# A change to a kernel

A Trainium2 kernel in raw Bass. Each change is traced through the code before it is run; then its result is given, and at the end why.

## The inputs

From the reference program:

~~~python
D_MODEL = 1024
BATCH = 1
SEQ = 256
DEPTH = 2
A_HEADS = 4
A_HEAD_DIM = 128
D_A = A_HEADS * A_HEAD_DIM
CHUNK = 128
B_GROUPS = 4
D_B = D_MODEL - D_A
B_CONV = 3
D_IN_AB = 2 * D_A + 3 * D_B
D_RNN = D_MODEL
LRU_HEADS = 8
LRU_HEAD_DIM = D_RNN // LRU_HEADS
C_CONV = 4
LRU_C = 8.0
N_GROUPS = 4
EXPERTS_PER_GROUP = 8
N_EXPERTS = N_GROUPS * EXPERTS_PER_GROUP
TOP_K = 2
D_EXPERT = 512
MOE_BLOCK = 128
N_EVEN = (DEPTH + 1) // 2
N_ODD = DEPTH // 2
EPS = 1e-6
POOL_WINDOWS = (2, 4, 8, 16)
POOL_GROUPS = len(POOL_WINDOWS)
POOL_GROUP_DIM = D_MODEL // 8
POOL_DIM = POOL_GROUPS * POOL_GROUP_DIM
POOL_WMAX = max(POOL_WINDOWS)
HEAD_DIM = 64
N_Q_HEADS = D_MODEL // 128
N_KV_HEADS = 2
GQA_GROUP = N_Q_HEADS // N_KV_HEADS
ATTN_DIM = N_Q_HEADS * HEAD_DIM
KV_DIM = N_KV_HEADS * HEAD_DIM
WINDOW = 128
BLOCK = 128
ROPE_THETA = 500000.0
ROT_DIM = HEAD_DIM // 4
N_BRANCHES = 2
IN_DIM = POOL_DIM + ATTN_DIM + 2 * KV_DIM + N_BRANCHES * D_MODEL
D_FF = 2816
def setup_inputs(seed=0):
    out = dict(first_inputs(seed))
    for name, value in second_inputs(seed + 1).items():
        if name != "x":
            out[name + "_2"] = value
    return out
def setup_inputs(seed=0):
    import zlib
    import numpy as np
    out = dict(_drawn_inputs(seed))
    spreads = {}
    factors = {'c_b_a': 8.0,
     'c_b_x': 5.849,
     'moe_b_rg': 4.089,
     'q_norm_2': 8.0,
     'k_norm_2': 8.0,
     'sinks_2': 46.118}
    for name, (base, spread) in spreads.items():
        noise = np.random.default_rng([zlib.crc32(name.encode()), seed]).standard_normal(out[name].shape)
        drawn = base * np.exp(spread * noise) if base else spread * noise
        out[name] = __import__('jax').numpy.asarray(drawn.astype(out[name].dtype))
    for name, factor in factors.items():
        out[name] = (out[name] * factor).astype(out[name].dtype)
    return out
~~~

## The kernel

This version passes the check below. Parts that the changes do not touch are left out, as marked.

~~~python
import numpy as np
import concourse.bass as bass
from concourse import mybir
from concourse.alu_op_type import AluOpType as ALU
F32 = mybir.dt.float32
I32 = mybir.dt.int32
BF16 = mybir.dt.bfloat16
F32R = mybir.dt.float32r
ACTF = mybir.ActivationFunctionType
X = mybir.AxisListType.X
P = 128
D = 1024
KD = D // P
T = 256
TT = T // P
# ... lines 16 to 20 left out
D_EXP = 512
# ... lines 22 to 39 left out
EXP_F = KD * D_EXP
WORK_F = 8912
SCRATCH_F = 10080
def constant_table():
# ... lines 44 to 46 left out
    parts.append(("before", (i[:, None] < i[None, :]) * 1.0))
# ... lines 48 to 78 left out
def dense_chunks():
# ... lines 80 to 99 left out
    for l in range(2):
        for s, w in ((f"f1{l}", "w_ffn1"), (f"m{l}", None), (f"f2{l}", "w_ffn2")):
            if w:
# ... lines 103 to 105 left out
                continue
# ... lines 107 to 112 left out
class Signal:
# ... lines 114 to 116 left out
    def up(self, *event):
        self.n += self.step
        self.at[event] = self.n
        return self.sem
    def value(self, event):
        return self.step if self.known is None else self.known[event]
class Waiting:
    def __init__(self, e):
        self.e, self.seen = e, {}
    def wait_ge(self, signal, *event):
        value = signal.value(event)
        if self.seen.get(signal.name, 0) < value:
            self.seen[signal.name] = value
            self.e.wait_ge(signal.sem, value)
def build(nc, a, out, known):
    G, V, S, TE = nc.gpsimd, nc.vector, nc.scalar, nc.tensor
    PE, ACT, DVE, POOL, SP = (Waiting(e) for e in (nc.tensor, nc.scalar, nc.vector, nc.gpsimd, nc.sync))
# ... lines 134 to 139 left out
    products = signal("products")
    rounded = signal("rounded")
    acted = signal("acted")
    remainder = signal("remainder")
    vec = signal("vec")
# ... lines 145 to 168 left out
    xflat, _ = place("xT", KD * T)
    hflat, _ = place("hT", KD * T)
    xT, hT = k_view(xflat, T), k_view(hflat, T)
# ... lines 172 to 174 left out
    both = [place(n, KD)[0] for n in ("gain_both", "gain_squared")]
# ... lines 176 to 198 left out
    ps = nc.alloc_psum_tensor("ps", [P, 8, 512], F32)
    bank = [ps[:, b, :] for b in range(8)]
# ... lines 201 to 244 left out
    U, L = N_HEADS, T + EDGE
# ... lines 246 to 259 left out
    sq = of_tokens(p1)
# ... lines 261 to 265 left out
    squares_of_moe = view(work, EXP_F, KD)
    y_halves = [k_view(place(f"y_{h}", KD * T, F32R, work_at + 4 * j * KD * T)[0], T) for j, h in enumerate(("hi", "lo"))]
    ms = small_q[:, 0:TT * U].rearrange("p (a u) -> p a u", a=TT)
# ... lines 269 to 278 left out
    AS_LOADED = [key for key, _, split in chunks
# ... lines 280 to 291 left out
    STAGES = ["ab", "moe0", "lru", "moe1", "f10", "m0", "f20", "f11", "m1", "f21"]
    LATER = STAGES[4:]
    AS_COLUMNS = ("ab", "m0", "m1")
    ROUTED = {"moe0": 0, "moe1": 1}
    before = dict(zip(STAGES, ["in"] + STAGES))
    GAIN = {"ab": small_of("norm_mix_g", 0, KD), "moe0": small_of("norm_ffn_g", 0, KD),
            "lru": small_of("norm_mix_g", KD, KD), "moe1": small_of("norm_ffn_g", KD, KD)}
    for l in range(2):
        GAIN[f"f1{l}"] = small_of("ln_ffn1_2", l * KD, KD)
        GAIN[f"m{l}"] = small_of("ln_mix_2", l * KD, KD)
        GAIN[f"f2{l}"] = small_of("ln_ffn2_2", l * KD, KD)
    GAIN["f10"] = both[0]
    FINAL = small_of("norm_final_g")
    def after_of(s):
        return STAGES[STAGES.index(s) + 1] if s != STAGES[-1] else None
# ... lines 307 to 311 left out
    def x_event(s, q):
        p = before[s]
# ... lines 314 to 318 left out
    def seq(ins, *event):
        ins.then_inc(vec.up(*event), 1)
        DVE.e.wait_ge(vec.sem, vec.n)
        DVE.seen[vec.name] = vec.n
    def pool_seq(ins, *event):
        ins.then_inc(pooled.up(*event), 1)
# ... lines 325 to 334 left out
    def places(l):
# ... lines 336 to 346 left out
        last, after = {}, []
        for n, where in enumerate(taken):
            after.append(last.get(where))
            last[where] = n
        return taken, after, last
    PLACES = [places(l) for l in range(2)]
    def matrix_event(l, pr, s):
        ring, i = PLACES[l][0][pr * RING + s]
        at = {"a": 0, "b": 3, "x": 6, "w": 9}[ring] + i
        return (expert_ring + extra + further_places)[at], (matrix_loaded + extra_loaded + further_loaded)[at]
    FURTHER = [expert_ring[0:3] + expert_ring[4:6] + [extra[EXTRA[l][1][0] // 2]] for l in range(2)]
    def read_by(l, n):
        pr, s = divmod(n, RING)
        return ("gu", l, pr, s // 2) if s < 4 else ("down", l, pr)
    def last_of(l, *where):
        return read_by(l, PLACES[l][2][where])
    PT_BANK = (0, 1, 4, 5, 6, 7)
    BRANCH_BANK = ((2, 3, 0, 1), (4, 5, 6, 7))
    def pe_program(_):
        emptied = [()] * 8
        def claim(b, *by):
            if emptied[b]:
                PE.wait_ge(*emptied[b])
            emptied[b] = by
        def keep_awake(n, b):
            if emptied[b]:
                PE.wait_ge(*emptied[b])
            for _ in range(n):
                mm(bank[b], zeros[:, 0:P], zeros[:, :], start=True, stop=True)
        def triple(o, w, x, start, stop, **kw):
            mm(o, w[0], x[0], start=start, stop=False, **kw)
            mm(o, w[0], x[1], start=False, stop=False, **kw)
            return mm(o, w[1], x[0], start=False, stop=stop, **kw)
        def square_mean(s, b):
            claim(b, acted, "rms", s)
# ... lines 382 to 385 left out
                for tt in range(TT):
                    for j in range(2):
                        ins = mm(bank[b][:, T + tt:T + tt + 1], square_sum[:, j * T + tt * P:j * T + (tt + 1) * P],
                                 C("mean")[:, 0:1], start=j == 0, stop=j == 1)
            if s == "f10":
                PE.wait_ge(vec, "final_sum")
                ins = mm(bank[b][:, T:2 * T], C("mean"), final_sum, start=True, stop=True)
            ins.then_inc(products.up("ms", s), 1)
        def tile_products(key, b, ready, x=h_halves, ks=range(KD)):
            w = weights(key)
            for f in range(2):
                PE.wait_ge(remainder, key, f)
                for n, k in enumerate(ks):
                    PE.wait_ge(*ready(k))
                    ins = triple(bank[b][:, f * T:(f + 1) * T], [v[:, f, k, :] for v in w],
                                 [v[:, k, :] for v in x], n == 0, n == KD - 1)
                ins.then_inc(products.up(key, f), 1)
        def token_products(key, b, s):
            w = weights(key)
            PE.wait_ge(remainder, key, 1)
            for tt in range(TT):
                for k in range(KD):
                    PE.wait_ge(remainder, "h", s, k)
                    ins = triple(bank[b][:, tt * CHUNK:(tt + 1) * CHUNK],
                                 [h[:, k, tt * P:(tt + 1) * P] for h in h_halves],
                                 [v[:, :, k, :] for v in w], k == 0, k == KD - 1)
            ins.then_inc(products.up(key, 1), 1)
        def h_of(s):
            return lambda k: (remainder, "h", s, k)
        def project(s, first, ready, ks=range(KD), x=h_halves):
            after = after_of(s)
            for j in range(4):
                claim(1 + j, vec, "x", s, j)
                if (s, first + j) in AS_LOADED:
                    as_loaded((s, first + j), 1 + j, lambda k: (vec, "gy", k // 2), lru_gate)
                else:
                    tile_products((s, first + j), 1 + j, ready, x, ks=ks)
                if j and after in ROUTED:
                    logits(after, j - 1)
            if after in ROUTED:
                sums_of_tokens(after, 3)
                logits(after, 3)
        def logits(s, q):
            l, n = ROUTED[s], N_GROUPS + N_EXP
            if q == 0:
                PE.wait_ge(routers_loaded, "routers")
                claim(6, vec, "lg", l)
                claim(7, vec, "lg", l)
            if q == 2:
                sums_of_tokens(s, 2)
            for k in (2 * q, 2 * q + 1):
                PE.wait_ge(vec, "h", s, k)
                for tt in range(TT):
                    ins = mm(bank[6 + tt][:, 0:n], hT[:, k, tt * P:(tt + 1) * P], w_route[l][:, k, :],
                             start=k == 0, stop=k == KD - 1)
            if q == 3:
                ins.then_inc(products.up("route", l), 1)
        def sums_of_tokens(s, q):
            if q == 2:
# ... lines 445 to 459 stand in the diff
            claim(1, acted, "v", 0)
            first_token_products(("ab", 0), 1)
            claim(2, acted, "v", 1)
            token_products(("ab", 1), 2, "ab")
            PE.wait_ge(consts_loaded)
            square_mean("ab", 0)
            out_of = [("us", 0), ("us", 1), ("gc", 0), ("gc", 1), ("gx", 0), ("gx", 1), ("yb", 0), ("yb", 1)]
            for j, b in enumerate((3, 4, 5, 6, 7, 1, 3, 4)):
                claim(b, vec, *out_of[j])
                tile_products(("ab", 2 + j), b, h_of("ab"))
                if j == 1:
                    PE.wait_ge(vec, "ws", NA - 1)
                    claim(2, acted, "wsT")
# ... lines 473 to 475 left out
                if j == 6:
                    PE.wait_ge(vec, "ln", 1)
                    claim(0, vec, "ya", 1)
                    claim(2, vec, "ya", 3)
# ... lines 480 to 485 left out
        def lru():
            wa, wx = (k_view(slot(("lru", n))[:, 0:KD * P], P) for n in ("c_w_a", "c_w_x"))
            def gates(g):
                for m in range(2):
                    claim(2 + m, acted, "tanh", g, m)
# ... lines 491 to 495 left out
            for j, b in enumerate((0, 1, 2, 0)):
                claim(b, vec, "xr_in", j)
                if j:
                    tile_products(("lru", j), b, h_of("lru"))
# ... lines 500 to 505 left out
            for j in range(4):
                if j < 2:
                    gates(j)
                elif j == 2:
                    gates(2)
                    gates(3)
                claim(4 + j, vec, "scaled_gate", j)
                tile_products(("lru", 4 + j), 4 + j, h_of("lru"))
            project("lru", 8, lambda k: (remainder, "gy", k // 2))
        def as_loaded(key, b, ready, x):
            w = k_view(slot(key), CHUNK)
            PE.wait_ge(dense_loaded[place_of[key]], *key)
            for f in range(2):
                for k in range(KD):
                    PE.wait_ge(*ready(k))
# ... lines 521 to 533 left out
        def moe(l):
            s = f"moe{l}"
            for b in range(4):
                claim(1 + b, acted, "h_tok", l, b)
                for j in range(4):
                    i = 4 * b + j
                    ins = TE.transpose(bank[1 + b][:, j * P:(j + 1) * P],
                                       hT[:, i % KD, (i // KD) * P:(i // KD + 1) * P], C("ident"))
                ins.then_inc(products.up("h_tok", s, b), 1)
            PE.wait_ge(vec, "chosen", l)
            claim(7, vec, "ranked", l)
            b7 = bank[7]
            mm(b7[:, 0:N_EXP], C("before"), chosen[:, 0, :], start=True, stop=True)
            mm(b7[:, N_EXP:2 * N_EXP], C("ones"), chosen[:, 0, :], start=True, stop=False)
            mm(b7[:, N_EXP:2 * N_EXP], C("before"), chosen[:, 1, :], start=False, stop=True)
# ... lines 549 to 565 left out
        def gate_up(pr, m, matrix, ks=range(KD)):
            half = D_EXP // 2
            for k in ks:
                for x in range(2):
                    w = k_view(matrix[x], D_EXP)
                    for hf in range(2):
                        c = (2 * x + hf) * CAP
                        ins = mm(bank[2 + pr][c:c + CAP, m * half:(m + 1) * half],
                                 xs[:, k, (2 * pr + x) * CAP:(2 * pr + x + 1) * CAP],
                                 w[:, k, hf * half:(hf + 1) * half], start=k == 0, stop=k == KD - 1)
# ... lines 576 to 595 left out
        def quad(l, qd):
            PE.wait_ge(vec, "pick", l, qd)
            claim(0, acted, "xs", l, qd)
            gather(0).then_inc(products.up("gather", l, qd, 0), 1)
            claim(1, vec, "xs", l, qd)
            gather(1).then_inc(products.up("gather", l, qd, 1), 1)
            PE.wait_ge(acted, "xs", l, qd)
            for pr in range(2):
                claim(2 + pr, vec, "hid", l, qd, pr)
                for m in range(2):
                    if 2 * qd + pr == LAST_PAIR and m == 1:
                        last_up(l, pr)
                        continue
                    matrix = []
                    for x in range(2):
                        where, event = matrix_event(l, 2 * qd + pr, 2 * m + x)
                        PE.wait_ge(event, l, 2 * qd + pr, 2 * m + x)
                        matrix.append(where)
                    if pr + m == 0:
                        for i in range(PARTS):
# ... lines 616 to 620 left out
                            elif qd == 0:
                                ins.then_inc(products.up("gu", l, 0, 0, i), 1)
                        claim(5, acted, "spread", l, qd)
                        PE.wait_ge(vec, "pick_g", l, qd)
                        transposes(5, pick_g).then_inc(products.up("pickT", l, qd), 1)
                        continue
                    gate_up(pr, m, matrix).then_inc(products.up("gu", l, 2 * qd + pr, m), 1)
                PE.wait_ge(vec, "hid", l, qd, pr)
                claim(4, vec, "hidT", l, qd, pr)
                transposes(4, hid[pr]).then_inc(products.up("hidT", l, qd, pr), 1)
                PE.wait_ge(vec, "hidT", l, qd, pr)
                if pr == 0:
                    claim(6, acted, "y", l, qd)
                    claim(7, vec, "y", l, qd)
                if 2 * qd + pr == LAST_PAIR:
                    last_down(l, pr)
                    continue
                matrix = []
                for x in range(2):
                    where, event = matrix_event(l, 2 * qd + pr, 4 + x)
                    PE.wait_ge(event, l, 2 * qd + pr, 4 + x)
# ... lines 642 to 646 left out
            for q, b in enumerate((5, 0, 1, 4)):
                claim(b, vec, "mx", l, qd, q)
# ... lines 649 to 695 left out
        def ffn(s):
            def gate_up_of(g):
                claim(2 * (g % 2), vec, "gate", s, g)
                if (s, "g", g) in AS_LOADED:
                    first_products(s, 2 * (g % 2))
                else:
                    tile_products((s, "g", g), 2 * (g % 2), h_of(s))
                claim(2 * (g % 2) + 1, vec, "up", s, g)
                tile_products((s, "u", g), 2 * (g % 2) + 1, h_of(s))
                if g == 0:
                    square_mean(s, 3)
            def down(g):
# ... lines 708 to 715 left out
                for n, (f, k) in enumerate(steps):
                    PE.wait_ge(remainder, key, f)
                    ins = triple(bank[4 + k // 2][:, (k % 2) * T:(k % 2 + 1) * T], [v[:, f, k, :] for v in w],
# ... lines 719 to 721 left out
                    elif not last and k == KD - 1:
                        ins.then_inc(products.up(key, f), 1)
            gate_up_of(0)
            for q in range(4):
                claim(4 + q, vec, "x", s, q)
# ... lines 727 to 730 left out
        def mix(l):
            s = f"m{l}"
            for j in range(13):
                b = 1 + j if j < 3 else 6 + j % 2
                if j < 3:
                    claim(b, acted, "qkv", s, j)
# ... lines 737 to 739 left out
                else:
                    claim(b, vec, *(("u", s, j) if j < 5 else ("scaled", s, j)))
                    tile_products((s, j), b, h_of(s))
                if j == 7:
                    PE.wait_ge(vec, "rope", s)
                    for tt in range(TT):
                        for j0, j1 in ((0, 4), (4, 5)):
                            bq = 1 + 2 * tt + j0 // 4
                            claim(bq, acted, "qkT", s, tt, j0)
# ... lines 749 to 752 left out
                if j == 8:
                    PE.wait_ge(acted, "qkT", s, 1, 4)
                    for b in range(6):
                        claim(b, vec, "score", s, *((1, b) if b < 4 else (0, b - 4)))
# ... lines 757 to 764 left out
                if j == 11:
# ... lines 766 to 768 left out
                    for b in range(2):
                        claim(b, vec, "poolY", s, 2 * b + 1)
# ... lines 771 to 779 left out
            for b in range(6):
                claim(PT_BANK[b], *((acted if b % 2 == 0 else vec), "pT", s, b))
# ... lines 782 to 791 left out
            claim(2, acted, "oT", s, 0)
            claim(3, acted, "oT", s, 1)
# ... lines 794 to 807 left out
        def branch(s, br, i):
# ... lines 809 to 813 left out
            claim(b, vec, "merge", s, br, i)
# ... lines 815 to 829 left out
        if key in (("ab", 0), ("ab", 1)) or (key[0][0] == "m" and key[1] in (0, 1, 2)):
# ... lines 831 to 834 left out
    def act_program(_):
# ... lines 836 to 839 left out
            probes[0] += 1
            S.activation(probe[:, :], C("eps"), function).then_inc(acted.up("probe", probes[0]), 1)
        def hi(key, halves=(0, 1)):
            ACT.wait_ge(dense_loaded[place_of[key]], *key)
            for f in halves:
                if turn[key] >= 2:
                    ACT.wait_ge(products, *used(halved[turn[key] - 2], f))
                if key[0] in ("lru", "f10"):
                    ACT.wait_ge(products, *last_of(0 if key[0] == "lru" else 1, "b", turn[key] % 2))
                S.copy(half_of(key, f, 0), tile_of(slot(key), key, f)).then_inc(rounded.up(key, f), 1)
# ... lines 850 to 855 stand in the diff
            ACT.wait_ge(*x_event(s, q))
            if s == "lru":
                ACT.wait_ge(products, *last_of(0, "b", 2))
            elif s == "f10":
                ACT.wait_ge(products, *last_of(1, "b", 2))
                ACT.wait_ge(vec, "gain_both")
            elif halves_free[s]:
                ACT.wait_ge(products, *halves_free[s])
            for k in (2 * q, 2 * q + 1):
                S.activation(h_halves[0][:, k, :], xT[:, k, :], ACTF.Copy, scale=GAIN[s][:, k:k + 1]).then_inc(
                    rounded.up("h", s, k), 1)
        def whole(s):
            for k in range(KD):
# ... lines 869 to 871 left out
                S.activation(whole_h[:, k, :], xT[:, k, :], ACTF.Copy, scale=GAIN[s][:, k:k + 1]).then_inc(
                    acted.up("whole", s, k), 1)
        def squares(s):
            if s in hT_free:
                ACT.wait_ge(*hT_free[s])
            elif s != "ab":
                ACT.wait_ge(products, "ms", before[s])
            for q in range(4):
                S.activation(pair(hT, q), pair(xT, q), ACTF.Square).then_inc(acted.up("sq", s, q), 1)
        def rms_later(s, b):
            ACT.wait_ge(products, "ms", s)
            n = T + TT if s in AS_COLUMNS else T
            S.activation(root[:, 0:n], bank[b][:, 0:n], ACTF.Sqrt, bias=C("eps")).then_inc(acted.up("rms", s), 1)
        def ab():
# ... lines 886 to 891 left out
            table(ACTF.Sqrt)
# ... lines 893 to 897 left out
            for j in range(2):
                ACT.wait_ge(products, ("ab", j), 1)
                for tt in range(TT):
                    c = slice(j * CHUNK, (j + 1) * CHUNK)
                    ins = S.activation(v_tok_ab[:, tt, c], bank[1 + j][:, tt * CHUNK:(tt + 1) * CHUNK], ACTF.Gelu_apprx_tanh,
                                       scale=of_token[:, tt:tt + 1], accum_out=ab_stat[:, 2 * tt + j:2 * tt + j + 1])
                ins.then_inc(acted.up("v", j), 1)
            for j in range(2):
                hi(("ab", 4 + j))
                ACT.wait_ge(vec, "us", j)
                S.activation(pair(ab_y, j), pair(ab_y, j), ACTF.Gelu_apprx_tanh).then_inc(acted.up("u", j), 1)
# ... lines 909 to 911 left out
            for tt in range(TT):
                ACT.wait_ge(acted, "v", 1)
                ins = S.activation(ab_cen[:, tt, :], v_tok_ab[:, tt, :], ACTF.Square, bias=ab_stat[:, 4 + tt:5 + tt],
# ... lines 915 to 918 left out
            S.activation(ab_stat[:, 8:10], ab_stat[:, 8:10], ACTF.Sqrt).then_inc(acted.up("std"), 1)
# ... lines 920 to 927 left out
        def project(s, first, ahead):
            after = after_of(s)
            for j in range(4):
                if j:
                    (gained if after in LATER else square_for_tokens)(after, j - 1)
                if j < len(ahead):
                    hi(ahead[j])
            (gained if after in LATER else square_for_tokens)(after, 3)
            if after in LATER:
                squares(after)
        def lru():
# ... lines 939 to 942 left out
            table(ACTF.Sqrt)
# ... lines 944 to 947 left out
            def first_tap(j):
                ACT.wait_ge(vec, "xr_in", j)
                for c in (2 * j, 2 * j + 1):
                    ins = S.activation(lru_xr[:, c, :], lru_pad[:, c, 0:T], ACTF.Identity, bias=small_of("c_conv_b", c, 1),
                                       scale=small_of("c_conv_w", c, 1))
                ins.then_inc(acted.up("tap", j), 1)
            def gates(g):
                for m in range(2):
                    ACT.wait_ge(products, "gate", g, m)
                    ACT.wait_ge(vec, "half_b")
                    for f in range(2):
                        h = 2 * g + f
                        ins = S.activation((lru_ra, lru_bx)[m][:, h, :], bank[2 + m][:, f * T:(f + 1) * T],
                                           ACTF.Tanh, bias=lru_cst[:, 4 + m, h:h + 1], scale=0.5)
                    ins.then_inc(acted.up("tanh", g, m), 1)
                ACT.wait_ge(acted, "tanh", g, 0)
                for h in (2 * g, 2 * g + 1):
                    less = lru_cst[:, 1, h:h + 1]
                    ins = S.activation(hT[:, h, :], lru_ra[:, h, :], ACTF.Tanh, bias=less, scale=less)
                ins.then_inc(acted.up("less", g), 1)
                ACT.wait_ge(acted, "less", g)
                for h in (2 * g, 2 * g + 1):
                    c = lru_cst[:, 0, h:h + 1]
                    ins = S.activation(lru_ra[:, h, :], lru_ra[:, h, :], ACTF.Exp, bias=c, scale=c)
# ... lines 972 to 974 left out
                S.activation(pair(lru_xr, g), pair(lru_ra, g), ACTF.Square).then_inc(acted.up("ra_squared", g), 1)
# ... lines 976 to 987 left out
            for g in range(4):
                ACT.wait_ge(vec, "factor", g)
                S.activation(pair(hT, g), pair(hT, g), ACTF.Sqrt).then_inc(acted.up("root", g), 1)
            for j in range(4):
                ACT.wait_ge(vec, "scaled_gate", j)
                S.activation(pair(lru_gate, j), pair(lru_gate, j), ACTF.Gelu_apprx_tanh).then_inc(acted.up("gelu", j), 1)
# ... lines 994 to 998 left out
        def moe(l):
            s = f"moe{l}"
            for tt in range(TT):
                ACT.wait_ge(products, "ms", s, tt)
                S.activation(root[:, T + tt:T + tt + 1], bank[5 * tt][:, 0:1], ACTF.Sqrt, bias=C("eps")).then_inc(
# ... lines 1004 to 1006 left out
            for b in range(4):
                S.activation(h_tok[:, 4 * b * P:4 * (b + 1) * P], bank[1 + b], ACTF.Copy,
                             scale=of_token[:, b // 2:b // 2 + 1]).then_inc(acted.up("h_tok", l, b), 1)
            table(ACTF.Exp)
            g = lg[:, :, 0:N_GROUPS]
            ACT.wait_ge(vec, "shifted", l)
            S.activation(g, g, ACTF.Exp).then_inc(acted.up("exp_g", l), 1)
            ACT.wait_ge(vec, "second", l)
            S.activation(gmx[:, :, 4:5], gmx[:, :, 4:5], ACTF.Exp).then_inc(acted.up("exp_e", l), 1)
            if l == 0:
                ACT.wait_ge(vec, "lam")
                S.activation(lru_cst[:, 1, :], lru_cst[:, 2, :], ACTF.Exp).then_inc(acted.up("lam"), 1)
# ... lines 1019 to 1025 left out
        def silu_of(pr):
            return S.activation(silu_g[pr], bank[2 + pr][:, 0:D_EXP // 2], ACTF.Silu)
# ... lines 1028 to 1064 left out
        def ffn(s):
# ... lines 1066 to 1072 left out
            def silu(n):
                ACT.wait_ge(vec, "gate", s, n)
                S.activation(silu_f[n % 2], silu_f[n % 2], ACTF.Silu).then_inc(acted.up("silu", s, n), 1)
# ... lines 1076 to 1096 left out
            if s != "f21":
                after = STAGES[STAGES.index(s) + 1]
                hi((after, 0) if after[0] == "m" else (after, "g", 0))
                for q in range(4):
                    gained(after, q)
                squares(after)
        def rms_final():
            ACT.wait_ge(vec, "mean_of")
            S.activation(mean_of, mean_of, ACTF.Sqrt, bias=C("eps")).then_inc(acted.up("rms_final"), 1)
        def exps(s, blk):
            nm, sk, sm = stat[:, 0:8], stat[:, 16:24], stat[:, 24:32]
            ACT.wait_ge(vec, "max", s, blk)
            for h in range(N_Q):
                S.activation(prob[blk][:, h, :], prob[blk][:, h, :], ACTF.Exp, bias=nm[:, h:h + 1],
                             accum_out=sm[:, h:h + 1])
            S.activation(sk, sk, ACTF.Exp).then_inc(acted.up("exp", s, blk), 1)
        def heads_of(s, j):
            ACT.wait_ge(products, (s, j), 1)
            for tt in range(TT):
                src = bank[1 + j][:, tt * CHUNK:(tt + 1) * CHUNK]
                if j < 2:
                    dst = qk[:, tt, 0:N_Q, :].rearrange("p (i g) c -> p i g c", g=2)[:, :, j, :]
                    ins = S.activation(dst, src.rearrange("p (i c) -> p i c", i=4), ACTF.Copy, scale=of_token[:, tt:tt + 1])
                else:
                    S.activation(qk[:, tt, N_Q:U, :].rearrange("p u c -> p (u c)"), src[:, 0:P], ACTF.Copy,
                                 scale=of_token[:, tt:tt + 1])
                    ins = S.activation(v_tok[:, tt, :], src[:, P:2 * P], ACTF.Copy, scale=of_token[:, tt:tt + 1])
            ins.then_inc(acted.up("qkv", s, j), 1)
        def mix(l):
            s = f"m{l}"
            hi((s, 1))
            for j in range(13):
# ... lines 1129 to 1138 left out
                if j >= 5:
                    c = 2 * (j - 5)
                    ACT.wait_ge(vec, "scaled", s, j)
                    S.activation(sig[:, c:c + 2, :], sig[:, c:c + 2, :], ACTF.Tanh, scale=0.5).then_inc(acted.up("sig", s, j), 1)
                if j == 3:
                    ACT.wait_ge(acted, "qkv", s, 2)
                    S.activation(sq.rearrange("p a u c -> p (a u) c"), qk.rearrange("p a u c -> p (a u) c"),
                                 ACTF.Square).then_inc(acted.up("qk_sq", s), 1)
                    mf = ms.rearrange("p a u -> p (a u)")
                    ACT.wait_ge(vec, "qk_ms", s)
                    S.activation(mf, mf, ACTF.Sqrt).then_inc(acted.up("qk_rms", s), 1)
# ... lines 1150 to 1180 left out
    def dve_program(_):
        def lo(key, halves=(0, 1)):
# ... lines 1183 to 1186 left out
        def lo_pair(event, halves, src, q):
            DVE.wait_ge(rounded, *event)
            V.tensor_tensor(pair(halves[1], q), pair(src, q), pair(halves[0], q).bitcast(F32),
                            ALU.subtract).then_inc(remainder.up(*event), 1)
        def less(s, q):
            for k in (2 * q, 2 * q + 1):
                DVE.wait_ge(rounded, "h", s, k)
                DVE.wait_ge(*x_event(s, q))
                V.scalar_tensor_tensor(h_halves[1][:, k, :], xT[:, k, :], GAIN[s][:, k:k + 1], h_halves[0][:, k, :].bitcast(F32),
                                       ALU.mult, ALU.subtract).then_inc(remainder.up("h", s, k), 1)
        def sum_squares(s):
            DVE.wait_ge(acted, "sq", s, 1)
            if s not in ("ab", "lru", "f10"):
                DVE.wait_ge(products, "ms", before[s])
            seq(V.tensor_tensor(square_sum, hflat[:, 0:2 * T], hflat[:, 2 * T:4 * T], ALU.add))
            for q in (2, 3):
                DVE.wait_ge(acted, "sq", s, q)
                seq(V.tensor_tensor(square_sum, square_sum, hflat[:, 2 * q * T:2 * (q + 1) * T], ALU.add),
                    *(("ss", s) if q == 3 else ()))
        def reciprocal_later(s):
            DVE.wait_ge(acted, "rms", s)
            n = T + TT if s in AS_COLUMNS else T
            seq(V.reciprocal(root_inverse[:, 0:n], root[:, 0:n]), "rinv", s)
        def add_to_x(s, q, b, scale):
            if s == "f10":
# ... lines 1212 to 1221 stand in the diff
                    less(after_of(s), j)
                else:
                    for k in (2 * j, 2 * j + 1):
                        DVE.wait_ge(vec, "x", s, j)
                        V.tensor_scalar(hT[:, k, :], xT[:, k, :], GAIN[after_of(s)][:, k:k + 1], None, ALU.mult).then_inc(
                            vec.up("h", after_of(s), k), 1)
        def entry():
            V.memset(zeros[:, :], 0.0).then_inc(vec.up("zeros"), 1)
            DVE.wait_ge(small_loaded)
            V.tensor_tensor(both[0], FINAL, small_of("ln_ffn1_2", 0, KD), ALU.mult).then_inc(vec.up("gain_both"), 1)
            V.tensor_tensor(both[1], FINAL, FINAL, ALU.mult).then_inc(vec.up("gain_squared"), 1)
            lambdas()
        def ab():
# ... lines 1235 to 1248 left out
            for j, b in enumerate((3, 4)):
# ... lines 1250 to 1252 left out
                if j == 0:
                    DVE.wait_ge(acted, "v", 1)
                    parts = ab_stat[:, 0:4].rearrange("p (a j) -> p a j", j=2)
                    seq(V.tensor_tensor(less_mean, parts[:, :, 0], parts[:, :, 1], ALU.add))
                    seq(V.tensor_scalar(less_mean, less_mean, -1.0 / D_A, None, ALU.mult), "less_mean")
            for j, b in enumerate((5, 6)):
                DVE.wait_ge(products, ("ab", 4 + j), 1)
                seq(V.tensor_tensor(pair(ab_acc, j), two(bank[b]), over_tiles(rinv_squared), ALU.mult), "gc", j)
                if j == 0:
                    DVE.wait_ge(acted, "var")
                    seq(V.tensor_scalar(std, ab_stat[:, 6:8], 1.0 / D_A, EPS, ALU.mult, ALU.add), "var")
# ... lines 1264 to 1266 left out
            for tt in range(TT):
                v = v_tok_ab[:, tt, :]
                V.tensor_scalar(v, v, less_mean[:, tt:tt + 1], less_std[:, tt:tt + 1], ALU.add, ALU.mult).then_inc(
                    vec.up("ln", tt), 1)
            for j, b in enumerate((7, 1)):
                DVE.wait_ge(products, ("ab", 6 + j), 1)
                seq(V.tensor_tensor(ab_gx[:, 2 * j:2 * j + 2, PAD_B:], two(bank[b]), pair(ab_acc, j), ALU.mult), "gx", j)
                for c in (2 * j, 2 * j + 1):
                    seq(V.tensor_scalar(ab_acc[:, c, :], ab_gx[:, c, 0:T], small_of("b_conv_w", c, 1), None, ALU.mult))
                    for tap in (1, 2):
                        seq(V.scalar_tensor_tensor(ab_acc[:, c, :], ab_gx[:, c, tap:tap + T],
                                                   small_of("b_conv_w", tap * NA + c, 1), ab_acc[:, c, :], ALU.mult, ALU.add))
# ... lines 1279 to 1287 left out
            for h in range(NA):
                m = bank[h // 2 * 2][:, (h % 2) * T:(h % 2 + 1) * T].rearrange("p (c t) -> p c t", c=TT)
                bias = small_of("a_ws_b", h * P, P).unsqueeze(1).to_broadcast([P, TT, P])
                seq(V.scalar_tensor_tensor(mixed[:, h, :].rearrange("p (c t) -> p c t", c=TT), m, small_of("a_ln_g", h, 1), bias,
                                           ALU.mult, ALU.add))
# ... lines 1293 to 1303 left out
        def decay():
# ... lines 1305 to 1307 left out
            seq(V.tensor_scalar(s, y, 2.0, None, ALU.add))
# ... lines 1309 to 1312 left out
            seq(V.tensor_scalar(pol, s2, 1.0 / (2 * terms + 1), 1.0 / (2 * terms - 1), ALU.mult, ALU.add))
            for n in range(terms - 2, -1, -1):
                seq(V.tensor_tensor(pol, pol, s2, ALU.mult))
                seq(V.tensor_scalar(pol, pol, 1.0 / (2 * n + 1), None, ALU.add))
            seq(V.tensor_tensor(pol, pol, s, ALU.mult))
            seq(V.tensor_scalar(s, lam, 0.0, None, ALU.min))
            seq(V.scalar_tensor_tensor(pol, pol, -2.0, s, ALU.mult, ALU.add))
# ... lines 1320 to 1323 left out
        def lru():
# ... lines 1325 to 1336 left out
            def convolve(j):
                DVE.wait_ge(acted, "tap", j)
                for tap in (1, 2, 3):
                    for c in (2 * j, 2 * j + 1):
                        if tap > 1:
                            DVE.wait_ge(vec, "conv", tap - 1, c)
                        V.scalar_tensor_tensor(lru_xr[:, c, :], lru_pad[:, c, tap:tap + T], small_of("c_conv_w", tap * KD + c, 1),
                                               lru_xr[:, c, :], ALU.mult, ALU.add).then_inc(
                                                   vec.up(*(("xr", c) if tap == 3 else ("conv", tap, c))), 1)
            def factors(g):
                DVE.wait_ge(acted, "tanh", g, 1)
                DVE.wait_ge(vec, "xr", 2 * g + 1)
                V.scalar_tensor_tensor(pair(lru_bx, g), pair(lru_bx, g), 1.0, pair(lru_xr, g), ALU.add, ALU.mult).then_inc(
                    vec.up("input", g), 1)
            def more_factors(g):
                DVE.wait_ge(acted, "ra_squared", g)
                V.scalar_tensor_tensor(pair(hT, g), pair(lru_xr, g), 1.0, pair(hT, g), ALU.add, ALU.mult).then_inc(
# ... lines 1354 to 1381 left out
            for g in range(4):
                DVE.wait_ge(acted, "root", g)
                DVE.wait_ge(vec, "input", g)
                seq(V.tensor_tensor(pair(lru_bx, g), pair(lru_bx, g), pair(hT, g), ALU.mult), "bx", g)
                for h in (2 * g, 2 * g + 1):
                    ins = V.tensor_tensor_scan(lru_xr[:, h, :], lru_ra[:, h, :], lru_bx[:, h, :], 0.0, ALU.mult, ALU.add)
# ... lines 1388 to 1405 left out
        def route(l):
# ... lines 1407 to 1411 left out
            for tt in range(TT):
                ins = V.scalar_tensor_tensor(lg[:, tt, :], bank[6 + tt][:, 0:n], of_token[:, tt:tt + 1],
                                             small_of("moe_b", l * n, n), ALU.mult, ALU.add)
# ... lines 1415 to 1417 left out
            seq(V.tensor_scalar(tmp_e.rearrange("p a (g j) -> p a g j", g=N_GROUPS), in_g, -2.0 * NEG, NEG, ALU.mult, ALU.add))
# ... lines 1419 to 1421 left out
            seq(V.scalar_tensor_tensor(ev, one1, 2 * NEG, ev, ALU.mult, ALU.add))
            first_max(tmp_e, ev, C("rank_e"), N_EXP, col_of[4], col_of[1])
            seq(V.tensor_tensor(chosen, one1, tmp_e, ALU.add), "chosen", l)
# ... lines 1425 to 1428 left out
            seq(V.scalar_tensor_tensor(posm, k_view(bank[7][:, 0:TT * N_EXP], N_EXP), 1.0, chosen, ALU.add, ALU.mult))
        def weigh(l):
            DVE.wait_ge(acted, "exp_g", l)
            seq(V.tensor_reduce(col_of[2], lg[:, :, 0:N_GROUPS], X, ALU.add))
            seq(V.reciprocal(col_of[2], col_of[2]))
            DVE.wait_ge(acted, "exp_e", l)
            seq(V.tensor_scalar(col_of[5], col_of[4], 1.0, None, ALU.add))
# ... lines 1436 to 1440 left out
            seq(V.tensor_tensor(gates, gates, tmp_e, ALU.add))
# ... lines 1442 to 1466 left out
        def add_quad(b, q):
            xsl = xflat[:, q * 2 * T:(q + 1) * 2 * T]
            return V.tensor_tensor(xsl, bank[b], xsl, ALU.add)
# ... lines 1470 to 1513 left out
        def places_back(l, tag, passes):
            shift = again_done[l, tag][4]
            V.tensor_scalar(posm, posm, float(passes * CAP), None, ALU.add).then_inc(shift, 1)
            V.wait_ge(shift, passes + 1)
        def further(l, tag, passes):
            fp, fa, fv, _, shift = again_done[l, tag]
            with V.Fori(0, passes) as p:
                V.tensor_scalar(posm, posm, -float(CAP), None, ALU.add).then_inc(shift, 1)
# ... lines 1522 to 1544 left out
        def final_squares():
            DVE.wait_ge(vec, "gain_squared")
            for k in range(KD):
                DVE.wait_ge(acted, "sq", "f10", k // 2)
                g = both[1][:, k:k + 1]
                if k:
                    ins = V.scalar_tensor_tensor(final_sum, hT[:, k, :], g, final_sum, ALU.mult, ALU.add)
                else:
                    ins = V.tensor_scalar(final_sum, hT[:, k, :], g, None, ALU.mult)
# ... lines 1554 to 1563 left out
        def x_final():
            for k in range(KD):
                V.scalar_tensor_tensor(xT[:, k, :], xT[:, k, :], FINAL[:, k:k + 1], rinv_final, ALU.mult, ALU.mult).then_inc(
                    vec.up("x_final", k), 1)
        def ffn(s):
# ... lines 1569 to 1617 left out
            if s != "f21":
                after = STAGES[STAGES.index(s) + 1]
                lo((after, 0) if after[0] == "m" else (after, "g", 0))
            for q in range(4):
                DVE.wait_ge(products, key, "q", q)
                add_to_x(s, q, 4 + q, 0.5)
                if s != "f21" and q:
                    less(after, q - 1)
            if s != "f21":
                less(after, 3)
        def head_norm(s):
            l = int(s[1])
            qf, sf = qk.rearrange("p a u c -> p (a u) c"), sq.rearrange("p a u c -> p (a u) c")
            mf = ms.rearrange("p a u -> p (a u)")
            DVE.wait_ge(acted, "qk_sq", s)
            seq(V.tensor_reduce(mf, sf, X, ALU.add))
            seq(V.tensor_scalar(mf, mf, 1.0 / HD, EPS, ALU.mult, ALU.add), "qk_ms", s)
# ... lines 1635 to 1651 left out
            for tt in range(TT):
                V.tensor_tensor(x1[:, tt], rt[0][:, tt], rt[1][:, tt], ALU.subtract)
                ins = V.tensor_tensor(x2[:, tt], rt[2][:, tt], rt[3][:, tt], ALU.add)
            ins.then_inc(vec.up("rope", s), 1)
            yield
        def softmax(s, blk):
# ... lines 1658 to 1663 left out
            for q in range(8 // nh):
                ins = V.scalar_tensor_tensor(
                    pb[:, q * nh:(q + 1) * nh, :], bank[q if blk else 4 + q].rearrange("p (h k) -> p h k", h=nh), HD ** -0.5,
                    band.unsqueeze(1).to_broadcast([P, nh, w]), ALU.mult, ALU.add)
# ... lines 1668 to 1677 left out
            seq(V.tensor_tensor(sm, sm, sk, ALU.add))
            seq(V.reciprocal(sm, sm))
            seq(V.tensor_tensor(pb, pb, sm.unsqueeze(2).to_broadcast([P, N_Q, w]), ALU.mult), "prob", s, blk)
        def merge(s, br, i):
# ... lines 1682 to 1685 left out
            seq(V.scalar_tensor_tensor(dst, sig[:, br * 8 + k0:br * 8 + k0 + 2, :], 1.0, two(bank[b]), ALU.add, ALU.mult),
                "merge", s, br, i)
            if br == 1:
                m = merged[:, k0:k0 + 2, :]
                V.tensor_tensor(m, m, dst, ALU.add).then_inc(vec.up("merged", s, i), 1)
                lo_pair(("merged", s, i), y_halves, merged, i)
        def mix(l):
# ... lines 1693 to 1695 left out
            for j in range(13):
# ... lines 1697 to 1704 left out
                elif 3 <= j < 5:
# ... lines 1706 to 1710 left out
                elif j >= 5:
# ... lines 1712 to 1719 left out
                elif 8 <= j < 11:
                    next(past, None)
                elif j == 11:
# ... lines 1723 to 1751 left out
    def pool_program(_):
        def pools(s):
# ... lines 1754 to 1761 left out
            for n, w in enumerate(WINDOWS):
                sh = w // 2
                pool_seq(G.tensor_tensor(dst[:, n:, EDGE:L], src[:, n:, EDGE:L], src[:, n:, EDGE - sh:L - sh], ALU.add))
# ... lines 1765 to 1770 left out
        def first_sums(s):
            q = [work[:, EXP_F + i * 2 * T:EXP_F + (i + 1) * 2 * T] for i in range(3)]
            POOL.wait_ge(acted, "sq", s, 1)
            pool_seq(G.tensor_tensor(square_sum, q[0], q[1], ALU.add))
            POOL.wait_ge(acted, "sq", s, 2)
            pool_seq(G.tensor_tensor(square_sum, square_sum, q[2], ALU.add), "ss", s)
        for s in ROUTED:
# ... lines 1778 to 1781 left out
    def sp_program(_):
# ... lines 1783 to 1785 left out
        def dense_load(n):
            key = order[n]
            if n >= RING:
# ... lines 1789 to 1791 left out
                elif old in AS_LOADED:
                    SP.wait_ge(products, old, 1)
                elif old[0] == "lru":
                    SP.wait_ge(products, "gate", 3, 1)
                elif old[1] == "pool_w":
# ... lines 1797 to 1806 left out
        def matrix(l, pr, s):
            dst, event = matrix_event(l, pr, s)
            sync.dma_start(dst, matrix_source(l, pr, s)).then_inc(event.up(l, pr, s), 16)
        def piece(l, n, i, parts, said_by=None):
            pr, s = divmod(n, RING)
            dst, event = matrix_event(l, pr, s)
            c = slice(i * EXP_F // parts, (i + 1) * EXP_F // parts)
            said = said_by.up(l) if said_by else event.up(l, pr, s, *(() if i == parts - 1 else (i,)))
            sync.dma_start(dst[:, c], matrix_source(l, pr, s)[:, c]).then_inc(said, 16)
        def experts(l, first, last):
            for n in range(first, last):
# ... lines 1818 to 1823 left out
                elif n == N_MATRIX - 4:
# ... lines 1825 to 1829 left out
                elif n == N_MATRIX - 2:
# ... lines 1831 to 1835 left out
                elif old != 1 and n not in (N_MATRIX - 3, N_MATRIX - 1):
# ... lines 1837 to 1839 left out
        def next_chunks(l, first, last):
            for n in range(first, last):
# ... lines 1842 to 1884 left out
        for l in range(2):
# ... lines 1886 to 1890 left out
            for i, both in enumerate(EXTRA[l]):
                for d in both:
                    old = [k for k in order[:last] if place_of[k] == d][-1]
                    SP.wait_ge(products if old in AS_LOADED else remainder, old, 1)
# ... lines 1895 to 1973 left out
~~~

## The check

Each version is built for the chip and then run in the instruction-level simulator with its race detector on. The run must end, and the outputs must be finite and agree with the reference within bounds. A version can fail by a data race, a semaphore race, a deadlock, NaN or inf, wrong values, a read of memory that it has not written, or a refusal by the build. The simulator fills memory that was never written with NaN and refuses most reads of bytes that still belong to an earlier tile.

## Change 1, to the kernel above

~~~diff
--- before.py
+++ after.py
@@ -445,15 +445,15 @@
                 for tt in range(TT):
                     claim(5 * tt, acted, "rms", s, tt)
                 PE.wait_ge(pooled, "ss", s)
-            else:
-                PE.wait_ge(acted, "sq", s, 3)
             x = k_view(square_sum, T) if q == 2 else pair(squares_of_moe, 3)
-            for tt in range(TT):
-                for j in range(2):
+            for j in range(2):
+                if q == 3:
+                    PE.wait_ge(acted, "sq", s, 3, *(() if j else ("half",)))
+                for tt in range(TT):
                     ins = mm(bank[5 * tt][:, 0:1], x[:, j, tt * P:(tt + 1) * P], C("mean")[:, 0:1],
                              start=q == 2 and j == 0, stop=q == 3 and j == 1)
-                if q == 3:
-                    ins.then_inc(products.up("ms", s, tt), 1)
+                    if q == 3 and j == 1:
+                        ins.then_inc(products.up("ms", s, tt), 1)
         def ab():
             PE.wait_ge(vec, "zeros")
             keep_awake(16, 7)
@@ -850,6 +850,12 @@
         def square_for_tokens(s, q):
             if q == 0:
                 table(ACTF.Sqrt)
+            if q == 3:
+                for f in range(2):
+                    ACT.wait_ge(vec, "x", before[s], 3, *(() if f else ("half",)))
+                    S.activation(squares_of_moe[:, KD - 2 + f, :], xT[:, KD - 2 + f, :], ACTF.Square).then_inc(
+                        acted.up("sq", s, 3, *(() if f else ("half",))), 1)
+                return
             ACT.wait_ge(*x_event(s, q))
             S.activation(pair(squares_of_moe, q), pair(xT, q), ACTF.Square).then_inc(acted.up("sq", s, q), 1)
         def gained(s, q):
@@ -1212,10 +1218,22 @@
                 DVE.wait_ge(vec, "x_final", 2 * q + 1)
             xs_ = xflat[:, q * 2 * T:(q + 1) * 2 * T]
             V.scalar_tensor_tensor(xs_, bank[b], scale, xs_, ALU.mult, ALU.add).then_inc(vec.up("x", s, q), 1)
+        def last_pair_to_x(s, key, scale):
+            for f in range(2):
+                k, event = KD - 2 + f, ("x", s, 3, *(() if f else ("half",)))
+                DVE.wait_ge(products, key, f)
+                V.scalar_tensor_tensor(xT[:, k, :], bank[4][:, f * T:(f + 1) * T], scale, xT[:, k, :], ALU.mult, ALU.add).then_inc(
+                    vec.up(*event), 1)
+                DVE.wait_ge(vec, *event)
+                V.tensor_scalar(hT[:, k, :], xT[:, k, :], GAIN[after_of(s)][:, k:k + 1], None, ALU.mult).then_inc(
+                    vec.up("h", after_of(s), k), 1)
         def project(s, first, ahead, scale):
             for j in range(4):
                 if j < len(ahead):
                     lo(ahead[j])
+                if j == 3 and after_of(s) in ROUTED:
+                    last_pair_to_x(s, (s, first + j), scale)
+                    continue
                 DVE.wait_ge(products, (s, first + j), 1)
                 add_to_x(s, j, 1 + j, scale)
                 if after_of(s) in LATER:
~~~

### Trace

1. Hunks in order.
 - Hunk 1, `sums_of_tokens`: the loops over `j` and `tt` swap; at q 3 each `j` waits on `acted`, with j 0 taking `("sq", s, 3, "half")` and j 1 taking `("sq", s, 3)`. It touches column 0 of banks 0 and 5, and `products ("ms", s, tt)`.
 - Hunk 2, ACT `square_for_tokens`: at q 3 there are two activations into `squares_of_moe[:, 6]` and `[:, 7]`, each waiting on its half of `vec "x"` and raising its half of `acted "sq"`.
 - Hunk 3, DVE: new `last_pair_to_x` reads `bank[4]` by halves, writes `xT` and `hT` at k 6 and 7, and raises `vec` x half, h 6, x full, h 7.
 - Hunk 3, DVE `project`: j 3 goes to it when `after_of(s)` is moe0 or moe1, so s is ab or lru.

2. Start flags in `sums_of_tokens`. Does the swap damage the accumulation? At q 2 the order is j 0 tt 0 (start, bank 0), j 0 tt 1 (start, bank 5), j 1 tt 0, j 1 tt 1. At q 3 it is j 0 tt 0, j 0 tt 1, then j 1 tt 0 (stop), j 1 tt 1 (stop). Each bank gets one start, first, then three adds. A start clears only its own bank, and 0 and 5 differ, so the sums hold.

3. Increments of `ms`. With q 3 and j 1, tt 0 raises `("ms", s, 0)` and tt 1 raises `("ms", s, 1)`. Each is on the last matmul of its bank, and matmuls complete in program order. ACT then reads bank 0 while TensorE may write bank 5, which is a different bank.

4. Event names. `("sq", s, 3, "half")` is raised at f 0 and `("sq", s, 3)` at f 1, in that order. `*(() if f else ("half",))` agrees in all three places. `before["moe0"]` is "ab" and `before["moe1"]` is "lru", the same s that `last_pair_to_x` receives. Waits on the full x event, such as `claim(4, vec, "x", s, 3)`, therefore cover both reads of bank 4.

5. Is there a cycle? DVE waits `products key 0`, raised inside `tile_products` before any sum of squares. ACT waits for x half. TensorE reaches `sums_of_tokens(after, 3)` only after all four chunks, then waits for ACT. ACT's `square_for_tokens(after, 3)` follows only `hi(ahead[...])` and earlier squares, so the chain runs one way. `logits(after, 3)` waits for h 6 and h 7, which DVE raises with no need of TensorE beyond key 1. No cycle appears.

6. Does each half event of the products exist? In `tile_products`, `ins.then_inc(products.up(key, f), 1)` stands inside the f loop, so key 0 and key 1 are both raised. If an lru chunk is in `AS_LOADED`, `as_loaded` raises the events, but its increments are in omitted lines. That point stays open and the verdict does not lean on it.

7. Same-engine order on DVE. `xT[:, k, :]` is written, `vec` rises, and `DVE.wait_ge(vec, *event)` precedes the `tensor_scalar` that reads it. The f 1 update touches k 7 only. The scalar pointer is a loaded gain column. Operands are one PSUM tensor and one SBUF tensor, legal for VectorE. The accesses are in range: `bank[4][:, 0:256]` and `[:, 256:512]`.

8. Memory written earlier than before. `squares_of_moe` starts at word EXP_F = 4096 of work, so k 6 covers words 5632 to 5887. `y_halves` occupy byte offsets 0 to 8191 and 8192 to 16383 of work, words 0 to 4095. There is no overlap with what those products read. The place of `lru_gate` is left out. `hT[:, 6]` was last used in lru by the root and bx steps, which come before `gy`, so the earlier write there is behind them.

9. Now bank 4 itself. TensorE for j 3 uses bank 1 + 3 = 4. In `tile_products`, f 0 writes `bank[b][:, 0:256]` with 8 × 3 = 24 matmuls and raises key 0. It then does `PE.wait_ge(remainder, key, 1)` and writes `bank[b][:, 256:512]` with 24 more. Does anything stop TensorE between the halves until DVE has read the first? The only waits in f 1 are `remainder` for the second half of the weights and `ready(k)` for inputs, already met by f 0. `lo(ahead[j])` for these weights comes earlier on DVE, so that wait holds nothing back either.

10. DVE at f 0 waits only for `products, key, 0` and then reads `bank[4][:, 0:256]` on all 128 partitions. Each f 1 matmul outputs 128 partitions into columns 256 to 511. Each fp32 bank has 512 columns, so both are in the one 2 KiB bank and share all four quadrants. The Trainium skill's PSUM page states that a TensorE write and a VectorE read of one bank and quadrant together raise a collision even on disjoint columns, and that waits must guard by bank, not by address.

11. Could the timing keep them apart anyway? The read starts as the f 0 products finish, and f 1 begins directly after. Twenty-four matmuls of 256 columns take microseconds, and the read of 256 columns falls inside them. The removed path had `DVE.wait_ge(products, (s, first + j), 1)`, which placed the read after both halves, with the claim guarding reuse. That order no longer exists for the first half.

12. Do other places in the printed code read a half bank while the other half is filled? `silu_of` reads `bank[2 + pr][:, 0:D_EXP // 2]`, but the wait before it is left out, so it says nothing either way. The printed waits of `heads_of`, the gx step and the v activations all ask for event 1. Their pattern keeps the reader behind the whole bank.

13. Weighing. Names, values, accumulation flags and the data flow all close, and the numbers would be right if bank sharing were harmless. The one thing met is at stage ab, j 3: DVE reads bank 4 columns 0 to 255 while TensorE writes columns 256 to 511, with no wait between them. It recurs in lru if the last chunk takes the same path. The forecast is a PSUM bank conflict reported as a data race. The remaining doubt is whether the detector judges by bank or only by bytes.

Verdict before the run: it fails with a data race (chance of passing: 36 in 100).

### Result

The version failed with a data race.

~~~text
PsumBankConflict: PSUM bank conflict (core 0): DVE READ(ps) and the earlier PE WRITE(ps) both use PSUM bank 4, partitions 0-31, and nothing orders them: the earlier instruction is PE instruction #677 and engine DVE is only synchronized with PE instructions through #658.
Prior Instruction I-818 :  PE Matmult out=[dt.float32@ps_set+2304:[[4096, 128], [1, 256]]] in=[dt.float32r@h_hi_70_set+1536:[[2048, 128], [1, 256]], dt.float32r@w_hi0_66_set+1792:[[2048, 128], [1, 128]]] start_tensor_calc=False stop_tensor_calc=False tile_size=(128, 128) tile_position=(0, 0) 
Current Instruction I-16864 : DVE TensorScalarPtr wait:S[products]>=28 out=[dt.float32@xT_51_set+1536:[[2048, 128], [1, 256]]] in=[dt.float32@ps_set+2048:[[4096, 128], [1, 256]], 1, dt.float32@xT_51_set+1536:[[2048, 128], [1, 256]]] op0=AluOpType.mult reverse0=False op1=AluOpType.add reverse1=False apply_transpose=False is_tensor_scalar_addr=False is_scalar_tensor_tensor=True is_tensor_tensor_scan=False negate_second_output=False  update:S[vec]++1
~~~

## Trying a fix

Steps 9 to 11 found this: the PE Matmult at ps+2304 fills columns 256 to 511 of bank 4 while DVE, satisfied by products>=28, reads ps+2048. The fix tried here: `last_pair_to_x` waits for key 1.

~~~diff
--- before.py
+++ after.py
@@ -1222,5 +1222,5 @@
             for f in range(2):
                 k, event = KD - 2 + f, ("x", s, 3, *(() if f else ("half",)))
-                DVE.wait_ge(products, key, f)
+                DVE.wait_ge(products, key, 1)
                 V.scalar_tensor_tensor(xT[:, k, :], bank[4][:, f * T:(f + 1) * T], scale, xT[:, k, :], ALU.mult, ALU.add).then_inc(
                     vec.up(*event), 1)
~~~

Key 1 is raised on the last matmul into bank 4, so both reads follow every write there, in ab and in lru. The half events of x, the squares and the sums stay split. Early writes to `hT` and `squares_of_moe` also fall behind the last chunk's products again. No count changes and no cycle arises, since key 1 needs nothing from this update. The remaining risk is a fault in the split squares that the first one hid. Chance of passing: 88 in 100.

The patched version passed the check.

The run confirms that waiting for key 1 removes the conflict, and that no other fault shows with the split events; the patched version was not run on a chip. The patch cures the fault and gives up the overlap of the first half's read with the second half's products. That key 1 follows every write in lru as well rests on left-out lines.

## Why change 1 failed

The deciding rule is in the PSUM page of the Trainium skill: accesses by two engines have to be ordered per bank and quadrant, even on disjoint columns. Before the change, `DVE.wait_ge(products, (s, first + j), 1)` gave that order by putting the read behind both halves. The page measured error 1004 and wrong read data for such overlaps, so on a chip the same overlap could end in that error and wrong values (not run).

The trace in hindsight. Steps 9 and 10 decided it: nothing holds TensorE between the halves, and the two halves share bank 4. Recounted, 24 matmuls per half and words 5632 to 5887 for k 6 of the squares stand. Step 9 on the place of `lo(ahead[j])` and step 8 on the last uses of `hT` rested partly on left-out lines. Step 8 also compared the squares with `y_halves`, as if the last products read them: the message shows the matmul of bank 4 reading `h_hi`, and the place of `h_halves` is not in the printed lines, so that comparison showed nothing about the overlap. The result settles step 13's doubt: the checker judges by bank. Step 6's doubt narrows: the patched version no longer waits on key 0 of the last chunk, though how `as_loaded` raises key 1 is still in left-out lines. The patched version keeps the split events and squares, but reads bank 4 only after both halves.

To carry over. When a consumer's wait is moved from the last half of a PSUM bank to the first, check whether TensorE still writes the other half of that bank. Disjoint columns do not separate two engines; different banks, different quadrants of one bank or an ordered wait do.
